# A change to a kernel

A Trainium2 kernel in Tile. Each change is traced through the code before it is run; then its result is given, and at the end why.

## The inputs

From the reference program:

~~~python
D_MODEL = 1024
BATCH = 1
SEQ = 1024
DEPTH = 1
DA_HEADS = 4
DA_QK_DIM = 64
DA_V_DIM = 2 * DA_QK_DIM
DA_QK_WIDTH = DA_HEADS * 2 * DA_QK_DIM
DA_WIDTH = DA_HEADS * DA_V_DIM
DN_HEADS = 4
DN_K_DIM = 128
DN_V_DIM = 128
DN_WIDTH = DN_HEADS * DN_V_DIM
DN_QKV_WIDTH = DN_HEADS * (2 * DN_K_DIM + DN_V_DIM)
CONV_WIDTH = 4
CHUNK = 64
MIX_WIDTH = DA_WIDTH + DN_WIDTH
D_FF = 4 * D_MODEL
Q_BLOCK = 128
EPS = 1e-6
IN_WIDTH = 2 * DA_QK_WIDTH + DA_WIDTH + DN_QKV_WIDTH + DN_WIDTH + 2 * DN_HEADS
SPLIT_1 = DA_QK_WIDTH
SPLIT_2 = SPLIT_1 + DA_QK_WIDTH
SPLIT_3 = SPLIT_2 + DA_WIDTH
SPLIT_4 = SPLIT_3 + DN_QKV_WIDTH
SPLIT_5 = SPLIT_4 + DN_WIDTH
SPLIT_6 = SPLIT_5 + DN_HEADS
kernel_name = "hymba_diffattn_gdn_sqrelu"
_drawn_inputs = setup_inputs
def setup_inputs(seed: int = 0) -> dict:
    key = jax.random.key(seed)
    ks = jax.random.split(key, 20)
    f32 = jnp.float32
    nrm = lambda k, shape, s: jax.random.normal(k, shape, f32) * s
    dt = jnp.exp(jax.random.uniform(ks[12], (DEPTH, DN_HEADS), f32, math.log(1e-3), math.log(1e-1)))
    return {
        "x": jax.random.normal(ks[0], (BATCH, SEQ, D_MODEL), f32),
        "norm1_w": 1.0 + nrm(ks[1], (DEPTH, D_MODEL), 0.02),
        "w_in": nrm(ks[2], (DEPTH, D_MODEL, IN_WIDTH), D_MODEL ** -0.5),
        "lambda_q1": nrm(ks[3], (DEPTH, DA_QK_DIM), 0.1),
        "lambda_k1": nrm(ks[4], (DEPTH, DA_QK_DIM), 0.1),
        "lambda_q2": nrm(ks[5], (DEPTH, DA_QK_DIM), 0.1),
        "lambda_k2": nrm(ks[6], (DEPTH, DA_QK_DIM), 0.1),
        "q_norm_w": 1.0 + nrm(ks[7], (DEPTH, DA_QK_DIM), 0.02),
        "k_norm_w": 1.0 + nrm(ks[8], (DEPTH, DA_QK_DIM), 0.02),
        "da_out_norm_w": 1.0 + nrm(ks[9], (DEPTH, DA_V_DIM), 0.02),
        "conv_w": nrm(ks[10], (DEPTH, CONV_WIDTH, DN_QKV_WIDTH), CONV_WIDTH ** -0.5),
        "A_log": jnp.log(jax.random.uniform(ks[11], (DEPTH, DN_HEADS), f32, 1.0, 16.0)),
        "dt_bias": dt + jnp.log(-jnp.expm1(-dt)),
        "dn_out_norm_w": 1.0 + nrm(ks[13], (DEPTH, DN_V_DIM), 0.02),
        "w_out": nrm(ks[14], (DEPTH, MIX_WIDTH, D_MODEL), MIX_WIDTH ** -0.5),
        "norm2_w": 1.0 + nrm(ks[15], (DEPTH, D_MODEL), 0.02),
        "w_up": nrm(ks[16], (DEPTH, D_MODEL, D_FF), D_MODEL ** -0.5),
        "w_down": nrm(ks[17], (DEPTH, D_FF, D_MODEL), D_FF ** -0.5),
    }
def setup_inputs(seed=0):
    import zlib
    import numpy as np
    out = dict(_drawn_inputs(seed))
    spreads = {}
    factors = {'lambda_q1': 4.156,
     'lambda_k1': 3.019,
     'lambda_q2': 8.0,
     'q_norm_w': 5.334,
     'k_norm_w': 5.876,
     'da_out_norm_w': 5.063,
     'dn_out_norm_w': 7.342,
     'norm2_w': 3.504}
    for name, (base, spread) in spreads.items():
        noise = np.random.default_rng([zlib.crc32(name.encode()), seed]).standard_normal(out[name].shape)
        drawn = base * np.exp(spread * noise) if base else spread * noise
        out[name] = __import__('jax').numpy.asarray(drawn.astype(out[name].dtype))
    for name, factor in factors.items():
        out[name] = (out[name] * factor).astype(out[name].dtype)
    return out
~~~

## The kernel

This version passes the check below. Parts that the changes do not touch are left out, as marked.

~~~python
import math
from contextlib import ExitStack
import concourse.bass as bass
import concourse.tile as tile
from concourse import mybir
from concourse.masks import make_identity
from concourse._compat import with_exitstack
F32 = mybir.dt.float32
F32R = mybir.dt.float32r
BF16 = mybir.dt.bfloat16
AF = mybir.ActivationFunctionType
ALU = mybir.AluOpType
AX = mybir.AxisListType
PSUM = bass.MemoryType.PSUM
DRAM = bass.MemoryType.DRAM
P = 128
SEQ = 1024
DM = 1024
KB = DM // P
NT = SEQ // P
HEADS = 4
DQK = 64
FF = 4096
EPS = 1e-6
LAM_INIT = 0.8 - 0.6 * math.exp(0.0)
UC = 260
MARGIN = 0.25
SCAN_START = 18000.0
MIX_T = 5000.0
MIX_A = 2500.0
DMA_T = 2500.0
AHEAD = 2
class Interleave:
    HOP = 180.0
    def __init__(self):
        self.now, self.held, self.queue, self.turns, self.streams, self.count = 0.0, {}, {}, {}, [], 0
    def add(self, prio, gen, delay=0.0, res=None):
        self.streams.append([prio, self.count, gen, self.now + delay, res])
        self.count += 1
        self.streams.sort(key=lambda x: x[:2])
    def pe(self, ns):
        self.now += ns
    def slot(self, eng, t, ns):
        busy = self.queue.setdefault(eng, [])
        busy[:] = [iv for iv in busy if iv[1] > self.now]
        for a, b in busy:
            if t + ns <= a:
                break
            t = max(t, b)
        busy.append((t, t + ns))
        busy.sort()
        return t + ns
    def chain(self, *ops, start=None):
        t = self.now if start is None else start
        prev = None
        for eng, ns in ops:
            t = self.slot(eng, t + (self.HOP if eng != prev else 0.0), ns)
            prev = eng
        return t + self.HOP + MARGIN * (t - (self.now if start is None else start))
    def hold(self, res, until):
        self.held[res] = until
    def bank(self, name, n=2, at=0.0):
        res = None
        while res != (name, self.turns.get(name, 0) % n):
            res = (name, self.turns.get(name, 0) % n)
            yield at, res
        self.turns[name] = self.turns.get(name, 0) + 1
        self.held[res] = 1e12
        return res
    def run(self):
        while self.streams:
            at = [max(x[3], self.held.get(x[4], 0.0)) for x in self.streams]
            i = next((i for i, t in enumerate(at) if t <= self.now), None)
            if i is None:
                self.now = min(at)
                continue
            x = self.streams[i]
            try:
                x[3], x[4] = next(x[2])
            except StopIteration:
                self.streams.remove(x)
def act(n, accum=False):
    return "S", 55.0 + 0.83 * n + (93.0 if accum else 0.0)
def vec(n, extra=0.0):
    return "V", 68.0 + 1.045 * n + extra
def powr(n):
    return "G", 180.0 + 285.0 * n
# ... lines 88 to 94 left out
):
    nc = tc.nc
    V, S, G, T = nc.vector, nc.scalar, nc.gpsimd, nc.tensor
# ... lines 98 to 103 left out
    const = ctx.enter_context(tc.tile_pool(name="const", bufs=1))
    dram = ctx.enter_context(tc.tile_pool(name="dram", bufs=1, space=DRAM))
    hpool = ctx.enter_context(tc.tile_pool(name="hpool", bufs=1))
    wctx = ctx.enter_context(ExitStack())
    wpool = wctx.enter_context(tc.tile_pool(name="wpool", bufs=1, side="right"))
    whpool = wctx.enter_context(tc.tile_pool(name="whpool", bufs=1, side="right"))
    FORMS = {"wraw": (wpool, [P, 2 * UC], F32, 2), "wL0": (wpool, [P, KB * UC], F32R, 1),
# ... lines 111 to 114 left out
    def laid(tag):
        if tag in ahead:
            return ahead.pop(tag)
        pool, shape, dt, bufs = FORMS[tag]
        return pool.tile(shape, dt, tag=tag, name=tag, bufs=bufs)
    def staged(tag):
        turns[tag] += 1
        return laid(f"{tag}{1 - turns[tag] % 2}")
    smalls = []
    for tag in ("wraw", "wL0", 0, 1, 2, "wL1", "padL", "wH0", "nss", "nr", "nrt", 3, "wH1", "padH"):
        if tag in FORMS:
            ahead[tag] = laid(tag)
        elif tag in range(4):
            smalls.append((wpool, whpool)[tag // 3].tile([P, 32], F32, name=f"small{tag}"))
        else:
            (wpool if tag == "padL" else whpool).tile([P, 8 if tag == "padL" else 80], F32, name=tag)
    zg_d = dram.tile([NT, P, 512], F32, name="zg_d")
    park_d = dram.tile([HEADS, NT, P, 5, P], F32, name="park_d")
    mixn_d = dram.tile([NT, P, 512], F32, name="mixn_d")
    mixa_d = dram.tile([NT, P, 512], F32, name="mixa_d")
    fsx_d = dram.tile([P, 1024], F32, name="fsx_d")
    fsg_d = dram.tile([P, 1024], F32, name="fsg_d")
    qk_d = dram.tile([2, 2, NT, P, 2, 2, P], F32, name="qk_d")
    v_d = dram.tile([2, NT, P, 2, P], F32, name="v_d")
    acc_d = dram.tile([NT, P, DM], F32, name="acc_d")
    ud = {i: dram.tile([FF // 512, P, 2, 512], F32, name=f"ud{i}") for i in range(1, 8)}
    hH = hpool.tile([P, KB, SEQ], F32R, name="hH")
    hL = hpool.tile([P, KB, SEQ], F32R, name="hL")
    def load_unit(src, ranges, k0=0, nk=KB, eng=None, rp=None):
# ... lines 144 to 149 left out
        for k in range(0, nk, st):
            raw = rp.tile([P, 2 * UC], F32, tag="wraw", name="wraw", bufs=8) if rp else laid("wraw")
# ... lines 152 to 159 left out
    def mm3(ps, lh, ll, rh, rl, n):
        for k in range(n):
            T.matmul(ps, lh(k), rh(k), start=(k == 0), stop=False)
            T.matmul(ps, lh(k), rl(k), start=False, stop=False)
            T.matmul(ps, ll(k), rh(k), start=False, stop=(k == n - 1))
    def nat(ps, tb, w, c0, c1, k0=0, nk=KB):
        wh, wl = w
        sl = slice(tb * P, (tb + 1) * P)
        mm3(ps, lambda k: hH[:, k0 + k, sl], lambda k: hL[:, k0 + k, sl],
            lambda k: wh[:, k, c0:c1], lambda k: wl[:, k, c0:c1], nk)
    def trn(ps, w, c0, hf):
        wh, wl = w
        sl = slice(hf * 512, (hf + 1) * 512)
        mm3(ps, lambda k: wh[:, k, c0:c0 + P], lambda k: wl[:, k, c0:c0 + P],
            lambda k: hH[:, k, sl], lambda k: hL[:, k, sl], KB)
    ident = const.tile([P, P], F32, name="ident")
    make_identity(nc, ident)
    neghalf = const.tile([P, 32], F32, name="neghalf")
    V.memset(neghalf, -0.5)
    poshalf = const.tile([P, 4], F32, name="poshalf")
    V.memset(poshalf, 0.5)
    def rstd(o, ss, scale, eps, pool, tag, n):
        t = pool.tile([P, n], F32, tag=tag, name=tag) if pool else laid(tag)
        V.tensor_scalar(t, ss, scale, eps, ALU.mult, ALU.add)
        G.tensor_tensor(o, t, neghalf[:, :n], ALU.pow)
    def to_hT(src, tb, psp, tag, k0=0, nk=KB, keep=None):
        sl = slice(tb * P, (tb + 1) * P)
        for g in range(0, nk, 4):
            ps = psp.tile([P, 512], F32, tag=tag, name="ps_tr")
            for j in range(4):
                T.transpose(ps[:, j * P:(j + 1) * P], src[:, (g + j) * P:(g + j + 1) * P], ident)
            psv = ps.rearrange("p (k t) -> p k t", k=4)
            ks = slice(k0 + g, k0 + g + 4)
            if keep is not None:
                S.copy(keep, psv)
            S.copy(hH[:, ks, sl], psv)
            V.tensor_tensor(hL[:, ks, sl], psv, hH[:, ks, sl].bitcast(F32), ALU.subtract)
    def normed(dst, src, wb, pool):
        sq = pool.tile([P, DM], F32, tag="nsq", name="nsq", bufs=1)
        ss = pool.tile([P, 2], F32, tag="nss", name="nss", bufs=2)
        S.activation(sq, src, AF.Square, accum_out=ss[:, 0:1])
        r = pool.tile([P, 1], F32, tag="nr", name="nr", bufs=2)
        rstd(r, ss[:, 0:1], 1.0 / DM, EPS, pool, "nrt", 1)
        V.scalar_tensor_tensor(dst, src, r, wb, ALU.mult, ALU.mult)
    pctx = ctx.enter_context(ExitStack())
    pj = pctx.enter_context(tc.tile_pool(name="pj", bufs=2, space=PSUM))
    p1ctx = ctx.enter_context(ExitStack())
    ph = p1ctx.enter_context(tc.tile_pool(name="ph", bufs=2, space=PSUM, side="right"))
    pm = p1ctx.enter_context(tc.tile_pool(name="pm", bufs=2, space=PSUM, side="right"))
    pt_ = p1ctx.enter_context(tc.tile_pool(name="pt_", bufs=2, space=PSUM, side="right"))
    spctx = ExitStack()
    sp = spctx.enter_context(tc.tile_pool(name="sp", bufs=1, reuse_waits="tile"))
    n1ctx = ExitStack()
    n1 = n1ctx.enter_context(tc.tile_pool(name="n1", bufs=1, side="right"))
    ab = const.tile([P, NT, 8], F32, name="ab")
    w1b = n1.tile([P, DM], F32, name="w1b")
    v4 = lambda t: t.rearrange("p (c d) -> p c d", d=P)
    def load_x(tb, parts=1):
        xt = n1.tile([P, DM], F32, tag="xt", name="xt", bufs=4)
        for i in range(parts):
            c = slice(i * DM // parts, (i + 1) * DM // parts)
            x_last[0] = nc.sync.dma_start(xt[:, c], x2[tb * P:(tb + 1) * P, c])
        return xt
    x_last = [None]
    def z_unit(u):
        ops = [staged(t).rearrange("p (k c) -> p k c", k=KB) for t in ("wH", "wL")]
        raws = []
        for k in range(0, KB, 2):
            raw = n1.tile([P, 2 * UC], F32, tag="wraw", name="wraw", bufs=8).rearrange("p (k c) -> p k c", k=2)
            nc.sync.dma_start(raw, w_in_v[:, k:k + 2, 3072 + UC * u:3072 + UC * (u + 1)])
            raws.append(raw)
        return ops, raws
    xt0 = load_x(0, 2)
    w1r = n1.tile([KB, P], F32, name="w1r")
# ... lines 234 to 238 left out
    w1c = n1.tile([P, KB], F32, name="w1c")
    hF = n1.tile([P, KB, P], F32, name="hF")
    def z_part(tb, u, ps, ks):
        (wh, wl), raws = wz[u]
        sl = slice(tb * P, (tb + 1) * P)
        for k in ks:
            if tb == 0:
                T.matmul(ps[:, :UC], hF[:, k, :], raws[k // 2][:, k % 2, :], start=(k == 0), stop=(k == KB - 1))
                continue
            T.matmul(ps[:, :UC], hH[:, k, sl], wh[:, k, :], start=(k == 0), stop=False)
            T.matmul(ps[:, :UC], hH[:, k, sl], wl[:, k, :], start=False, stop=False)
            T.matmul(ps[:, :UC], hL[:, k, sl], wh[:, k, :], start=False, stop=(k == KB - 1))
    def z_gate(tb, u, ps):
        n = UC if u == 0 else 252
        th = n1.tile([P, UC], F32, tag="zth", name="zth", bufs=2)
        S.activation(th[:, :n], ps[:, :n], AF.Tanh, scale=0.5)
        zg = n1.tile([P, UC], F32, tag="zg", name="zg", bufs=2)
        V.scalar_tensor_tensor(zg[:, :n], th[:, :n], 1.0, ps[:, :n], ALU.add, ALU.mult)
        if u == 1:
            V.tensor_copy(ab[:, tb, :], ps[:, 252:260])
        nc.sync.dma_start(zg_d[tb, :, UC * u:UC * u + n], zg[:, :n])
    def z_round(u, i):
        S.copy(wz[u][0][0][:, 2 * i:2 * i + 2], wz[u][1][i])
    def z_rest(u, i):
        wh, wl = [x[:, 2 * i:2 * i + 2] for x in wz[u][0]]
        V.tensor_tensor(wl, wz[u][1][i], wh.bitcast(F32), ALU.subtract)
    def z_bank():
        return pj.tile([P, 512], F32, tag="pj", name="ps_z")
    hns_ = {}
    def z_norm(tb):
        if tb < NT:
            hns_[tb] = n1.tile([P, DM], F32, tag="hn", name="hn", bufs=2)
            normed(hns_[tb], xts.pop(tb) if tb in xts else load_x(tb), w1b, n1)
    with tc.manual_schedule(engines={T.engine, V.engine, S.engine}):
        ps = ph.tile([P, 512], F32, tag="ph", name="ps_w")
# ... lines 274 to 278 left out
        sq = n1.tile([P, DM], F32, tag="nsq", name="nsq", bufs=1)
        ss = n1.tile([P, 2], F32, tag="nss", name="nss", bufs=2)
# ... lines 281 to 284 left out
        r0 = n1.tile([P, 1], F32, tag="nr", name="nr", bufs=2)
# ... lines 286 to 289 left out
        hn0 = n1.tile([P, DM], F32, tag="hn", name="hn", bufs=2)
        pts = []
        for i, c in enumerate(cuts):
            V.tensor_scalar(hn0[:, c], xt0[:, c], r0, None, ALU.mult)
            pts.append(pt_.tile([P, 512], F32, tag="pt", name="ps_tr"))
# ... lines 295 to 326 left out
    ones = n1.tile([P, P], F32, name="ones")
    V.memset(ones, 1.0)
    identb = const.tile([P, P], BF16, name="identb")
    V.tensor_copy(identb, ident)
    tri = sp.tile([P, P], F32, name="tri")
    G.affine_select(tri, ones, pattern=[[1, P]], compare_op=ALU.is_ge, fill=0.0,
                    base=0, channel_multiplier=-1)
    caus_f = n1.tile([P, P], F32, name="caus_f")
# ... lines 335 to 337 left out
    caus = const.tile([P, P], BF16, name="caus")
# ... lines 339 to 341 left out
    rows = n1.tile([50, P], F32, name="rows")
# ... lines 343 to 346 left out
    pv = const.tile([P, 50], F32, name="pv")
    ps = ph.tile([P, 512], F32, tag="ph", name="ps_pv")
    T.transpose(ps[:, :50], rows, ident[:50, :50])
    V.tensor_copy(pv, ps[:, :50])
    qw = const.tile([P, 1], F32, name="qw")
    V.tensor_scalar(qw, pv[:, 48:49], DQK ** -0.5, None, ALU.mult)
    kw = pv[:, 49:50]
    lamt = n1.tile([P, 4, DQK], F32, name="lamt")
    for i, lv in enumerate((lambda_q1, lambda_k1, lambda_q2, lambda_k2)):
        nc.sync.dma_start(lamt[:, i, :], lv.partition_broadcast(P))
    lamp = n1.tile([P, 2, DQK], F32, name="lamp")
    lamv = lamt.rearrange("p (a b) d -> p a b d", b=2)
    V.tensor_tensor(lamp, lamv[:, :, 0, :], lamv[:, :, 1, :], ALU.mult)
    lams = n1.tile([P, 2], F32, name="lams")
    V.tensor_reduce(lams, lamp, axis=AX.X, op=ALU.add)
    S.activation(lams, lams, AF.Exp)
    nlam = const.tile([P, 1], F32, name="nlam")
    V.tensor_tensor(nlam, lams[:, 1:2], lams[:, 0:1], ALU.subtract)
    V.tensor_scalar(nlam, nlam, -LAM_INIT, None, ALU.add)
    dawb = const.tile([P, P], F32, name="dawb")
    nc.sync.dma_start(dawb, da_out_norm_w.partition_broadcast(P))
    V.tensor_scalar(dawb, dawb, 1.0 - LAM_INIT, None, ALU.mult)
    dnwb = sp.tile([P, P], F32, name="dnwb")
# ... lines 370 to 373 left out
    c32 = lambda name: sp.tile([P, 32], F32, name=name)
    beta, gg, neg_eg, eg, elast, ediff = (c32(n) for n in ("beta", "gg", "neg_eg", "eg", "elast", "ediff"))
    alog = sp.tile([P, 4], F32, name="alog")
    nc.sync.dma_start(alog, A_log.partition_broadcast(P))
    dtb = sp.tile([P, 4], F32, name="dtb")
# ... lines 379 to 385 left out
    ea = sp.tile([P, 4], F32, name="ea")
    S.activation(ea, alog, AF.Exp)
    n32 = lambda name: sp.tile([P, 32], F32, name=name)
# ... lines 389 to 405 left out
    gghr = sp.tile([P, 32], F32R, name="gghr")
    gglr = sp.tile([P, 32], F32R, name="gglr")
# ... lines 408 to 410 left out
    ps = ph.tile([P, 512], F32, tag="ph", name="ps_g")
    T.matmul(ps[:, 0:32], tri, gg, start=True, stop=True)
    T.matmul(ps[:, 32:64], ones, gg, start=True, stop=True)
    cg = sp.tile([P, 64], F32, name="cg")
# ... lines 415 to 422 left out
    sf = s1ctx.enter_context(tc.tile_pool(name="sf", bufs=1, reuse_waits="tile", side="right"))
    sa = s1ctx.enter_context(tc.tile_pool(name="sa", bufs=1, reuse_waits="tile", side="right"))
    ones_s = sf.tile([P, P], F32, name="ones_s")
    G.memset(ones_s, 1.0)
    gt_f = sf.tile([P, P], F32, name="gt_f")
    G.affine_select(gt_f, ones_s, pattern=[[-1, P]], compare_op=ALU.is_gt, fill=0.0,
                    base=0, channel_multiplier=1)
    gt_r = sf.tile([P, P], F32R, name="gt_r")
    V.tensor_copy(gt_r, gt_f)
    blk = sf.tile([P, P], F32, name="blk")
# ... lines 433 to 435 left out
    def ta(name, bufs, dt=F32):
        return sa.tile([P, 512], dt, tag=name, name=name, bufs=bufs)
    ssq, ssk, rq, bp, kds, vsc = smalls + [sp.tile([P, 32], F32, name=n) for n in ("kds", "vsc")]
    def dn_proj(kind):
        base = 1536 + 512 * kind
        for pr in range(2):
            w = load_unit(w_in_v, [(base + 256 * pr, 256)], eng=V)
            for hl in range(2):
                h = 2 * pr + hl
                u = 4 * kind + h
                cp = sa.tile([P, 1028], F32, tag="cp", name="cp", bufs=2)
                G.memset(cp[:, 0:3], 0.0)
                for hf in range(2):
                    ps = pj.tile([P, 512], F32, tag="pj", name="ps_dn")
# ... lines 450 to 465 left out
    def skew(gen):
        prev = None
        for it in gen:
            if prev is not None:
                yield prev
            prev = it
        yield prev
    def park(h, hf, slot, src):
        nc.sync.dma_start(park_d[h, 4 * hf:4 * hf + 4, :, slot, :].rearrange("c p d -> p c d"), v4(src))
    def cols4(t, h, hf):
        return t[:, 8 * h + 4 * hf:8 * h + 4 * hf + 4]
    def bc_col(t):
        return t.unsqueeze(2).broadcast_to([P, 4, P])
    def bc_mask(t):
        return t.unsqueeze(1).broadcast_to([P, 4, P])
    def transposed(src):
        ps = pt_.tile([P, 512], F32, tag="pt", name="ps_t")
        for c in range(4):
            T.transpose(ps[:, c * P:(c + 1) * P], src[:, c * P:(c + 1) * P], ident)
        return ps
    def gram(l, r):
        ps = pm.tile([P, 512], F32, tag="pm", name="ps_m")
        for c in range(4):
            cs = slice(c * P, (c + 1) * P)
            T.matmul(ps[:, cs], l[:, cs], r[:, cs], start=True, stop=True)
        return ps
    dts = {}
    for h in range(HEADS):
        for hf in range(2):
# ... lines 495 to 497 left out
            pse = ph.tile([P, 512], F32, tag="ph", name="ps_e")
            T.matmul(pse, gt_r, rh, start=True, stop=False)
            T.matmul(pse, gt_r, rl, start=False, stop=True)
            dtm = sa.tile([P, 512], F32, name=f"dtm{h}{hf}")
# ... lines 502 to 504 left out
    fx = sf.tile([P, 1024], F32, name="fx")
    fg = sf.tile([P, 1024], F32, name="fg")
    ft = sf.tile([P, 256], F32, name="ft")
# ... lines 508 to 523 left out
    for h, hf, y, th in skew(dn_proj(1)):
# ... lines 525 to 533 left out
        sk = sp.tile([P, 4], F32, tag="sk", name="sk", bufs=2)
        V.tensor_scalar(sk, cols4(ssk, h, hf), 4.0 * EPS, None, ALU.add)
        r2 = sp.tile([P, 4], F32, tag="r2", name="r2", bufs=2)
# ... lines 537 to 539 left out
        L = sp.tile([P, 512], F32, tag="lw", name="lt", bufs=10)
# ... lines 541 to 553 left out
    for i in range(2):
        gb = sf.tile([P, 512], F32, name=f"gb{i}")
        G.memset(gb, 0.0)
        gbs.append(gb)
    W = {}
    def horner(hs, hf):
        pb, z = {}, {}
        for h in hs:
# ... lines 562 to 566 left out
            z[h] = sp.tile([P, 512], F32, tag="lw", name="W", bufs=10)
            V.transpose(z[h], gb)
        for h in hs:
            ps = ph.tile([P, 512], F32, tag="ph", name="ps_p")
# ... lines 571 to 573 left out
            pb[h] = sf.tile([P, 512], F32, tag="pb", name="pb", bufs=2)
            V.tensor_tensor(v4(pb[h])[:, :, 0:96], v4(ps)[:, :, 0:96], bc_mask(blk)[:, :, 0:96], ALU.mult)
        for m in (96, 64, 32):
            for h in hs:
                ps = ph.tile([P, 512], F32, tag="ph", name="ps_h")
# ... lines 579 to 607 left out
    for _ in inverse:
# ... lines 609 to 620 left out
    left = dict(reuse_waits="tile")
    s2ctx = ExitStack()
    pA = s2ctx.enter_context(tc.tile_pool(name="pA", bufs=1, space=PSUM, **left))
    pB = s2ctx.enter_context(tc.tile_pool(name="pB", bufs=1, space=PSUM, **left))
    sb = s2ctx.enter_context(tc.tile_pool(name="sb", bufs=1, **left))
# ... lines 626 to 628 left out
    ae = actx.enter_context(tc.tile_pool(name="ae", bufs=4, **right))
    dctx = ctx.enter_context(ExitStack())
    ap = dctx.enter_context(tc.tile_pool(name="ap", bufs=1, **right))
    sdctx = ExitStack()
    sd = sdctx.enter_context(tc.tile_pool(name="sd", bufs=1, **right))
    px = qctx.enter_context(tc.tile_pool(name="px", bufs=2, space=PSUM, **right))
    scctx = ctx.enter_context(ExitStack())
    qsc = scctx.enter_context(tc.tile_pool(name="qsc", bufs=1, space=PSUM, **right))
# ... lines 637 to 640 left out
    HF = (slice(0, 64), slice(64, 128))
    MM, TR = 219.0, 110.0
    def unit_time(eng="G", rate=1230.0):
        done = []
        for i in range(4):
            start = flow.now if i < 2 else done[i - 2]
            done.append(flow.chain(("S", 520.0), (eng, rate), start=start + DMA_T))
        return done
    def scan():
        St = {}
        psA = pA.tile([P, 512], F32, name="ps_A")
        PA = {h: psA[:, h * P:(h + 1) * P] for h in range(HEADS)}
        def load(c):
            pka = sb.tile([P, HEADS, 3, P], F32, tag="pka", name="pka", bufs=2)
            for h in range(HEADS):
                nc.sync.dma_start(pka[:, h], park_d[h, c, :, 0:3, :])
            return pka
        nxt = load(0)
        for c in range(NT):
            pk, rr_, yy = nxt, {}, {}
            if c > 0:
                for h in range(HEADS):
                    T.matmul(PA[h], pk[:, h, 0, :], St[h], start=True, stop=True)
                for h in range(HEADS):
                    i = cidx(h, c)
                    rr_[h] = sb.tile([P, P], F32, tag="sr", name="sr", bufs=4)
# ... lines 667 to 675 left out
            y4 = sb.tile([P, 512], F32, tag="sy", name="sy", bufs=2)
# ... lines 677 to 686 left out
            if c < NT - 1:
                for h in range(HEADS):
                    i = cidx(h, c)
                    Sn = sb.tile([P, P], F32, tag=f"S{h}", name=f"S{h}", bufs=2)
# ... lines 691 to 699 left out
    def scan_out(c, Sold, yy):
        pkb = {}
        for h in range(HEADS):
            pkb[h] = sb.tile([P, 2, P], F32, tag="pkb", name="pkb", bufs=5)
            nc.sync.dma_start(pkb[h], park_d[h, c, :, 3:5, :])
        zgt = sb.tile([P, 512], F32, tag="zgt", name="zgt", bufs=1)
# ... lines 706 to 708 left out
        oc = sb.tile([P, 512], F32, tag="oc", name="oc", bufs=2)
        so = sb.tile([P, 4], F32, tag="so", name="so", bufs=2)
        osq = sb.tile([P, P], F32, tag="osq", name="osq", bufs=1)
        yield flow.now + 2500, "pB"
        if c > 0:
            o1 = pB.tile([P, 512], F32, tag="pB", name="ps_o1")
# ... lines 715 to 720 left out
        o2 = pB.tile([P, 512], F32, tag="pB", name="ps_o2")
# ... lines 722 to 730 left out
        f = sb.tile([P, 4], F32, tag="of", name="of", bufs=2)
# ... lines 732 to 741 left out
        if c == NT - 1:
            s2ctx.close()
            spctx.close()
            mp = ctx.enter_context(tc.tile_pool(name="mp", bufs=1, **left))
# ... lines 746 to 748 left out
            pools["a2"] = bctx.enter_context(tc.tile_pool(name="a2", bufs=1, **left))
            pools["be"] = bctx.enter_context(tc.tile_pool(name="be", bufs=2, **left))
            pools["rsc"] = scctx.enter_context(tc.tile_pool(name="rsc", bufs=1, space=PSUM, **right))
            state["scan"] = True
    def row_tile(name):
        return pools["mp"].tile([P, DM], F32, tag="row", name=name, bufs=8)
    def prefetch_x(after):
        if state["scan"] and state["xs"] < NT:
            tb = state["xs"]
            state["xs"] += 1
            with tc.issue_after(after.ins):
                nc.sync.dma_start(accs[tb], x2[tb * P:(tb + 1) * P, :])
    late, accs = [], {}
    def da_turns():
        for i in range(4 * NT):
# ... lines 764 to 768 left out
            pt = px.tile([P, 512], F32, tag="px", name="ps_qkt")
            T.transpose(pt[:, 0:P], qn[:, 0:P], ident)
            T.transpose(pt[:, P:2 * P], qn[:, P:2 * P], ident)
            qa = sd.tile([P, 2, 256], F32R, tag="qa", name="qa", bufs=2)
# ... lines 773 to 784 left out
    def da_units():
        todo = [(g, kind) for g in range(2) for kind in (1, 0, 2)]
        def unit_w(i):
            g, kind = todo[i]
            return load_unit(w_in_v, [(512 * kind + 256 * g, 256)]), unit_time()
# ... lines 790 to 792 left out
        for i, (g, kind) in enumerate(todo):
            (wh, wl), wt = w
            for tb in range(NT):
                if tb == 0:
                    if i + 1 < len(todo):
                        w = unit_w(i + 1)
                    else:
# ... lines 800 to 802 left out
                ps = pj.tile([P, 512], F32, tag="pj", name="ps_qk")
                for k in range(KB):
# ... lines 805 to 807 left out
                    if k % 2 == 1:
                        flow.pe(6 * TR)
                        if k < KB - 1:
                            yield wt[k // 2 + 1], None
                while len(late) > 1:
                    yield flow.now + 50, None
                qn = sd.tile([P, 256], F32, tag="qn", name="qn", bufs=3)
# ... lines 815 to 820 left out
                else:
                    S.copy(qn, ps[:, :256])
                    sq = sd.tile([P, 256], F32, tag="qsq", name="qsq", bufs=1)
                    G.tensor_tensor(sq, qn, qn, ALU.mult)
                    sn = sd.tile([P, 4], F32, tag="sn", name="sn", bufs=2)
                    V.tensor_reduce(sn, sq.rearrange("p (a d) -> p a d", d=DQK), axis=AX.X, op=ALU.add)
                    rn = sd.tile([P, 4], F32, tag="rn", name="rn", bufs=2)
# ... lines 828 to 842 left out
    def load_head(h, pool):
        KS = []
        for m in range(2):
            k = pool.tile([P, SEQ], F32R, tag=f"KS{m}", name=f"KS{m}")
            nc.sync.dma_start(k.bitcast(F32).rearrange("p (b t) -> p b t", t=P),
                              qk_d[h // 2, 1, :, :, m, h % 2, :].rearrange("b p t -> p b t"))
            KS.append(k)
        return KS
    def load_v(h, pool):
        vt = pool.tile([P, NT, P], F32, tag="vt", name="vt")
        nc.sync.dma_start(vt, v_d[h // 2, :, :, h % 2, :].rearrange("t p e -> p t e"))
        return vt
    def load_q(h, tb):
        qa = ap.tile([P, 2, P], F32R, tag="qa", name="qa", bufs=2)
        qb = ap.tile([P, 2, P], F32R, tag="qb", name="qb", bufs=2)
        src = qk_d[h // 2, 0, tb, :, :, h % 2, :]
        nc.sync.dma_start(qa.bitcast(F32), src)
        nc.sync.dma_start(qb[HF[0]].bitcast(F32), src[HF[1]])
        nc.sync.dma_start(qb[HF[1]].bitcast(F32), src[HF[0]])
        return qa, qb
# ... lines 863 to 865 left out
    def scores():
# ... lines 867 to 872 left out
        for u, (h, tb) in enumerate(order):
# ... lines 874 to 888 left out
            if q is None:
                q = load_q(h, tb)
                yield flow.now + 3000, None
            while len(ready) > (AHEAD if state["scan"] else 0):
                yield flow.now + 100, None
            KS, vt = heads[h]
# ... lines 895 to 898 left out
            pe, ssum = [], ap.tile([P, 2], F32, tag="ssum", name="ssum", bufs=4)
            mx = ap.tile([P, 2], F32, tag="mx", name="mx", bufs=4)
            for m in range(2):
# ... lines 902 to 907 left out
                sc = sc.tile([P, 1024], F32, tag="sc", name="ps_sc")
# ... lines 909 to 920 left out
                e = ep.tile([P, SEQ], F32, tag="pexp", name="pexp")
# ... lines 922 to 927 left out
            ri = ap.tile([P, 2], F32, tag="ri", name="ri", bufs=4)
            V.reciprocal(ri, ssum)
            cf = ap.tile([P, 1], F32, tag="cf", name="cf", bufs=4)
            V.scalar_tensor_tensor(cf, ssum[:, 0:1], nlam, ri[:, 1:2], ALU.mult, ALU.mult)
            V.scalar_tensor_tensor(pe[0][:, :n], pe[1][:, :n], cf, pe[0][:, :n], ALU.mult, ALU.add)
            t = flow.chain(vec(10), vec(1, 60), vec(n, 100), start=t - flow.HOP)
            if u + 1 < len(order) and order[u + 1][0] // 2 < state["da"]:
                q = load_q(*order[u + 1])
            ready.append((h, tb, pe[0], ri, vt, t))
    def values():
        for _ in order:
# ... lines 939 to 942 left out
            for g in range(0, tb + 1, 4):
                r = yield from flow.bank("px")
                ng = min(4, tb + 1 - g)
                pt = px.tile([P, 512], F32, tag="px", name="ps_at")
                for j in range(ng):
                    T.transpose(pt[:, j * P:(j + 1) * P], pe[:, (g + j) * P:(g + j + 1) * P], ident)
                at = ap.tile([P, 512], F32, tag="at", name="at", bufs=2)
# ... lines 950 to 957 left out
            po = px.tile([P, 512], F32, tag="px", name="ps_o")
# ... lines 959 to 961 left out
            om = ap.tile([P, P], F32, tag="om", name="om", bufs=2)
            sq = ap.tile([P, P], F32, tag="osq2", name="osq2", bufs=1)
            so = ap.tile([P, 1], F32, tag="so2", name="so2", bufs=2)
            S.copy(om, po[:, :P])
            S.activation(sq, om, AF.Square, scale=ri[:, 0:1], accum_out=so)
            f = ap.tile([P, 1], F32, tag="of2", name="of2", bufs=2)
# ... lines 968 to 979 left out
    def turn(src, t, tb, k0, keep=None):
        r = yield from flow.bank("px", at=t)
        to_hT(src, tb, px, "px", k0, 4, keep)
        flow.pe(4 * TR)
        t = flow.chain(*[act(512)] * (1 if keep is None else 2), vec(512))
        flow.hold(r, t)
        landed[tb, k0] = t
    stored = {}
    def mixed_at(t):
        return max(stored[t]) if len(stored.get(t, ())) == HEADS else 1e12
    loads = []
    def mix_loads():
        while not (pre and state["scan"]):
            yield flow.now + 200, None
        for i in range(2 * NT):
            t = tiles[i % NT]
            while i >= 2 + state["mixed"] or (i >= NT and mixed_at(t) > flow.now):
                yield flow.now + 50, None
            mt = pools["a2"].tile([P, 512], F32, tag="mt", name="mt", bufs=2)
            nc.sync.dma_start(mt, (mixn_d if i < NT else mixa_d)[t])
            loads.append((mt, flow.now + (MIX_T if i < NT else MIX_A), t, 4 if i < NT else 0))
    def mixed():
# ... lines 1002 to 1013 left out
        pools["tp"] = tp = tpctx.enter_context(tc.tile_pool(name="tp", bufs=1, **left))
        for i in range(3):
            T_ops.append([tp.tile([P, 4, 512], F32R, tag=f"T{i}{x}", name=f"T{i}{x}") for x in "hl"])
        pools["uz"] = tpctx.enter_context(tc.tile_pool(name="uz", bufs=1, **left))
        pools["te"] = te = tctx.enter_context(tc.tile_pool(name="te", bufs=1, **left))
        pools["w2b"] = te.tile([P, DM], F32, name="w2b1")
        nc.sync.dma_start(pools["w2b"], norm2_w.partition_broadcast(P))
        xz = qctx.enter_context(tc.tile_pool(name="xz", bufs=1, space=PSUM, **right))
        banks["X0"] = xz.tile([P, 2, 512], F32, name="X0")
        banks["Y"] = xz.tile([P, 2, 512], F32, name="Y")
        state["free"] = True
    def outproj():
        while not (state["proj"] and state["scan"]):
            yield flow.now + 200, None
        aw = dctx.enter_context(tc.tile_pool(name="aw", bufs=1, **right))
        w2b0 = aw.tile([P, DM], F32, name="w2b0")
        pools["pf"] = pf = pfctx.enter_context(tc.tile_pool(name="pf", bufs=2, space=PSUM, **left))
        def half(kh, w, n, tb):
# ... lines 1032 to 1034 left out
            ps = pf.tile([P, 512], F32, tag="pf", name="ps_op")
# ... lines 1036 to 1048 left out
        def norm2(tb, pos):
            w2b = pools["w2b"] if state["free"] else w2b0
            hn = ae.tile([P, SEQ], F32, tag="pexp", name="hn2")
# ... lines 1052 to 1111 left out
        ups["ua1"] = tpctx.enter_context(tc.tile_pool(name="ua1", bufs=1, **left))
        banks["X1"] = qctx.enter_context(tc.tile_pool(name="pl", bufs=1, space=PSUM, **left)).tile(
# ... lines 1114 to 1117 left out
    def split(dst, src):
        S.copy(dst[0], src)
        V.tensor_tensor(dst[1], src, dst[0].bitcast(F32), ALU.subtract)
    def keep(tb):
        kept[tb] = row_tile("kept").rearrange("p (h k c) -> p h k c", h=2, k=4)
    def turn_b(hn, t, tb):
        sl = slice(tb * P, (tb + 1) * P)
        for i in range(2):
            r = yield from flow.bank("px", at=t)
            p = px.tile([P, 512], F32, tag="px", name="ps_tr")
# ... lines 1128 to 1139 left out
        def first():
            V.tensor_tensor(s1, s2, s1, ALU.subtract)
            S.copy(hH[:, k2, sl], s2)
        def second():
            V.tensor_tensor(hL[:, k2, sl], s2, hH[:, k2, sl].bitcast(F32), ALU.subtract)
            V.tensor_tensor(s2, s2, t1, ALU.subtract)
        held_back.append((first, second, lambda: split(T2, s2), lambda: V.tensor_tensor(t4, t4, s2, ALU.subtract),
                          lambda: split(T3, s1), lambda: split(T4, t4)))
    def backs():
        while len(normed_at) < NT:
            d = next((d for d in sorted(hns) if hns[d][1] <= flow.now), None)
            if d is None or not state["free"]:
# ... lines 1152 to 1159 left out
                normed_at[d] = landed[tiles[d], 4]
            else:
                yield from turn_b(hn, t, tiles[d])
                normed_at[d] = flow.now
    def feed():
        while len(kept) == 4 and len(raws) < 4 and 4 + len(raws) in normed2:
            i = len(raws)
            t = row_tile("raw").rearrange("p (k c) -> p k c", k=4)
            c = 256 * (i // 2)
            nc.sync.dma_start(t, w_up_v[:, (k1, k2)[i % 2], c:c + 256])
            raws.append(t)
    def first_ops(g):
        ops = []
        for tag, ks in (("wH", k1), (("wL", "wH")[g], k2)):
            o = staged(tag)
            o = o[:, :2048].rearrange("p (a k c) -> p a k c", a=2, k=4)
            for p in range(2):
                raw = laid("wraw")[:, :512]
                raw = raw.rearrange("p (k c) -> p k c", k=4)
                cs = slice(p * P, p * P + P)
                nc.sync.dma_start(raw, w_up_v[:, ks, 512 * g + p * P:512 * g + p * P + P])
                split((o[:, 0, :, cs], o[:, 1, :, cs]), raw)
            ops.append((o[:, 0], o[:, 1]))
        return ops
    def prod_up(ps, op, p, h, start, stop):
        cs = slice(p * P, p * P + P)
        for k in range(4):
            T.matmul(ps, op[0][:, k, cs], h[0][:, k, :], start=start and k == 0, stop=False, skip_group_check=True)
            T.matmul(ps, op[0][:, k, cs], h[1][:, k, :], start=False, stop=False, skip_group_check=True)
            T.matmul(ps, op[1][:, k, cs], h[0][:, k, :], start=False, stop=stop and k == 3, skip_group_check=True)
            yield k
    H_OPS = {1: (hH[:, k1, tok1], hL[:, k1, tok1]), 2: (hH[:, k2, tok1], hL[:, k2, tok1]),
             3: (hH[:, k2, tok2], hL[:, k2, tok2]), 5: (hH[:, k1, tok2], hL[:, k1, tok2])}
    def up_first():
        while not state["free"] or len([d for d in normed_at if d < 4]) < 4:
            yield flow.now + 50, None
        wu, wt = pools["wu"]
        yield max(normed_at[d] for d in range(4)), None
        for g in range(2):
            for i in range(2):
                if i == 0:
                    bank = [banks[f"X{g}"][:, p] for p in range(2)]
                elif g == 0:
                    bank = [banks["Y"][:, p] for p in range(2)]
                else:
                    while len(normed_at) < NT:
                        yield flow.now + 50, None
                    bank = banks["Z"] = [px.tile([P, 512], F32, tag="px", name=f"Z{p}") for p in range(2)]
                for p in range(2):
                    yield wt[2 * i + p], None
                    for k in prod_up(bank[p], wu[i], p, H_OPS[i + 1], True, i == 1):
                        flow.pe(680)
                        if k < 3:
                            yield flow.now, None
                    if (g, i, p) == (0, 1, 0):
                        while not state["out"]:
                            yield flow.now + 50, None
                        with tc.issue_after(normed_by[0].ins):
                            ahead = first_ops(1), unit_time("V", 610.0)
            if g == 0:
                wu, wt = ahead
    def read_first():
        a0 = pools["uz"].tile([P, 2, 512], F32, tag="ua0", name="ua0")
        S.copy(a0, banks["X0"])
        V.tensor_tensor(a0, a0, banks["Y"], ALU.add)
        act2(a0)
        nc.sync.dma_start(ud[1][0], a0)
        u[0] = {"a": a0}
    def act2(t, src=None):
        S.activation(t, t if src is None else src, AF.Relu)
        S.activation(t, t, AF.Square)
    pre = []
    flow.add(0, scan(), SCAN_START)
    flow.add(2, values())
    flow.add(3, scores())
    flow.add(1.6, da_turns())
    flow.add(4, da_units())
    flow.add(1.4, mix_loads())
    flow.add(1.5, mixed())
    flow.add(5, outproj())
    with tc.manual_schedule(engines={T.engine}):
        flow.run()
    feed()
    assert len(raws) == 4
    seam = ctx.enter_context(ExitStack())
    seam.enter_context(tc.manual_schedule(engines={T.engine, V.engine, S.engine}))
    actx.close()
    wctx.close()
    octx = ctx.enter_context(ExitStack())
    octx.enter_context(tc.tile_pool(name="pad", bufs=1, **right)).tile([P, 40], F32, name="pad")
    op_ = octx.enter_context(tc.tile_pool(name="op", bufs=1, **right))
    for name, side, tags in (("ur0", left, []), ("up0", right, ["ud", "c", "s3"]),
                             ("up1", right, ["b", "s4"])):
        pool = (tpctx if side is left else octx).enter_context(tc.tile_pool(name=name, bufs=1, **side))
        ups.update((tag, pool) for tag in tags)
        if not tags:
            ur0 = pool.tile([P, 4, 512], F32, name="ur0")
    ups["ua0"] = pools["uz"]
    X = [banks["X0"], banks["X1"]]
    Y, Z = banks["Y"], banks["Z"]
    H_OPS.update({6: T_ops[0], 7: T_ops[1], 4: T_ops[2]})
    NG = FF // 512
    CH = {1: "a", 2: "b", 5: "c", 6: "c", 3: "b", 7: "c", 4: "d"}
    WS = {5: ("c", "c", "d", ALU.add), 6: ("c", "c", "a", ALU.subtract), 3: ("b", "b", "c", ALU.subtract),
          7: ("c", "d", "c", ALU.subtract)}
    w = {0: dict(zip("abcd", raws))}
    def load_w(g, names):
        if g < NG:
            u.setdefault(g, {})
            for n in names:
                i = "abcd".index(n)
                c = 512 * g + 256 * (i // 2)
                t = row_tile("raw").rearrange("p (k c) -> p k c", k=4)
                nc.sync.dma_start(t, w_up_v[:, (k1, k2)[i % 2], c:c + 256])
                w.setdefault(g, {})[n] = t
    def operand(src):
        o = [op_.tile([P, 4, 256], F32R, tag="op", name="op", bufs=5) for _ in range(2)]
        split(o, src)
        return o
    def u_tile(g, n):
        tag = f"ua{g % 2}" if n == "a" else "ud" if n == "d" else n
        u[g][n] = ups[tag].tile([P, 2, 512], F32, tag=tag, name=tag, bufs=2 if n == "d" else 1)
        return u[g][n]
    puts = [[]]
    def put(g, n, i):
        puts[-1].append((ud[i][g], u[g][n]))
    def flush(keep):
        while len(puts) > keep:
            for d, t in puts.pop(0):
                nc.sync.dma_start(d, t)
    early = {}
    def combine(g, i):
        dst, l, r, op = WS[i]
        V.tensor_tensor(w[g][dst], w[g][l], w[g][r], op)
    def rounded(g, i):
        early[g, i] = [op_.tile([P, 4, 256], F32R, tag="op", name="op", bufs=5) for _ in range(2)]
        S.copy(early[g, i][0], w[g][CH[i]])
    def rest(g, i):
        o = early[g, i]
        V.tensor_tensor(o[1], w[g][CH[i]], o[0].bitcast(F32), ALU.subtract)
    def held(stage, tbs=range(4)):
        for i in tbs:
            held_back[i][stage]()
    held(0, [0, 1])
    held(1, [0, 1])
    held(2, [0, 1])
    combine(0, 5)
    rounded(0, 5)
    held(0, [2, 3])
    held(1, [2])
    rest(0, 5)
    held(1, [3])
    read_first()
    combine(0, 6)
    rounded(0, 6)
    combine(0, 3)
    held(2, [2, 3])
    rest(0, 6)
    combine(0, 7)
    held(3)
    def product(g, i):
        if i in WS and (g, i) not in early:
            combine(g, i)
        x, last = X[g % 2], g == NG - 1
        if i == 2:
            bank = Z
        elif i in (3, 5):
            bank = [Y[:, p] for p in range(2)]
        elif i == 4 and last:
            x = X[1 - g % 2]
            bank = [x[:, p] for p in range(2)]
        else:
            bank = [x[:, p] for p in range(2)]
        o = early.pop((g, i), None) or (operand(w[g][CH[i]]) if g > 1 or i > 2 else None)
        for p in range(2) if o else ():
            for _ in prod_up(bank[p], o, p, H_OPS[i], i in (1, 2, 5) or (i == 4 and last), i in (2, 3, 4)):
                pass
        t = u[g]
        if i == 1:
            S.copy(u_tile(g, "a"), x)
        elif i == 2:
            for p in range(2):
                V.tensor_tensor(t["a"][:, p], t["a"][:, p], bank[p], ALU.add)
            act2(t["a"])
            put(g, "a", 1)
        elif i == 5:
            S.copy(u_tile(g, "d"), Y)
        elif i == 6:
            S.copy(u_tile(g, "c"), x)
        elif i == 3:
            V.tensor_tensor(t["c"], t["c"], Y, ALU.add)
            act2(t["c"])
            V.tensor_tensor(u_tile(g, "s3"), t["a"], t["c"], ALU.subtract)
            put(g, "s3", 7)
        elif i == 7:
            V.tensor_tensor(t["d"], t["d"], x, ALU.add)
            if last:
                S.copy(u_tile(g, "b"), x)
            act2(t["d"])
            put(g, "d", 4)
            V.tensor_tensor(t["c"], t["c"], t["d"], ALU.add)
            put(g, "c", 5)
            V.tensor_tensor(t["a"], t["c"], t["a"], ALU.subtract)
            put(g, "a", 6)
        else:
            if last:
                V.tensor_tensor(t["b"], t["b"], x, ALU.add)
                act2(t["b"])
            else:
                act2(u_tile(g, "b"), x)
            put(g, "b", 2)
            V.tensor_tensor(u_tile(g, "s4"), t["b"], t["a"], ALU.subtract)
            put(g, "s4", 3)
    manual = ctx.enter_context(ExitStack())
    todo = [(0, 7), (1, 5), (0, 4)]
    for g in range(1, NG - 1):
        todo += [(g, 6), (g + 1, 1), (g, 3), (g + 1, 2), (g, 7), (g + 1, 5), (g, 4)]
    todo += [(NG - 1, i) for i in (6, 3, 7, 4)]
    load_w(1, "cdab")
    def step(g, i):
        puts.append([])
        product(g, i)
        flush(2)
    rounded(0, 3)
    step(0, 5)
    rest(0, 3)
    held(4)
    rounded(0, 7)
    step(0, 6)
    rest(0, 7)
    held(5)
    for g, i in ((1, 1), (1, 2), (0, 3)):
        step(g, i)
    seam.close()
    manual.enter_context(tc.manual_schedule(engines={T.engine}))
    for g, i in todo:
        step(g, i)
        if i == 7:
            load_w(g + 2, "ab")
        elif i == 4:
            load_w(g + 2, "cd")
    octx.close()
    ur = ctx.enter_context(tc.tile_pool(name="ur", bufs=1, **right))
    bankA = [X[0][:, 0], X[0][:, 1]] + Z
    bankB = [X[1][:, 0], X[1][:, 1], Y[:, 0], Y[:, 1]]
    views = [x[:, ks, ts] for ts, ks in ((tok1, k1), (tok1, k2), (tok2, k1), (tok2, k2)) for x in (hH, hL)]
    w_dn = w_down[0].rearrange("(s g h q p) c -> p s g h q c", p=P, q=2, h=2, g=2)
    NK = FF // 2048
    lo, hi = slice(0, 512), slice(512, 1024)
    turn_of = [0]
    for tb in tiles:
        accs[tb] = row_tile("acc")
    urs = [ur0] + [ur.tile([P, 4, 512], F32, name=f"ur{i}") for i in range(1, 4)]
    wds = [{} for _ in range(NK)]
    W_AT = dict(a=(0, lo), b=(0, hi), d=(1, hi), c=(1, lo))
    halves = [(kg, i, s) for kg in range(NK) for i in (1, 5, 6, 3, 7, 2, 4) for s in range(2)]
    def dn_raw(kg, n, s):
        h, cs = W_AT[n]
        if n == "c":
            t = ur.tile([P, 4, 512], F32, tag=f"c{s}", name="dw")
        else:
            t = pools["tp"].tile([P, 4, 512], F32, tag=f"T{'abd'.index(n)}{'hl'[s]}", name="dw")
        for g in range(2):
            ins = nc.sync.dma_start(t[:, 2 * g:2 * g + 2], w_dn[:, 2 * kg + s, g, h, :, cs])
        wds[kg].setdefault(n, []).append(t)
        return ins
    def u_raw(m):
        if m < len(halves):
            kg, i, s = halves[m]
            g0 = 4 * kg + 2 * s
            return nc.sync.dma_start(urs[max(m - 1, 0) % 4].rearrange("p (g q) t -> p g q t", g=2),
                                     ud[i][g0:g0 + 2].rearrange("g p q t -> p g q t"))
    def load_acc():
        for tb in tiles:
            nc.sync.dma_start(accs[tb], acc_d[tb])
    def split4(dst, src):
        for j in (0, 2):
            split([x[:, j:j + 2] for x in dst], src[:, j:j + 2])
# ... lines 1438 to 1477 left out
        def both(dst, l, r):
            for s in range(2):
                V.tensor_tensor(wd[dst][s], wd[l][s], wd[r][s], ALU.subtract)
# ... lines 1481 to 1501 left out
_INS = ['x', 'norm1_w', 'w_in', 'lambda_q1', 'lambda_k1', 'lambda_q2', 'lambda_k2', 'q_norm_w', 'k_norm_w',
        'da_out_norm_w', 'conv_w', 'A_log', 'dt_bias', 'dn_out_norm_w', 'w_out', 'norm2_w', 'w_up', 'w_down']
_OUTS = [((1, 1024, 1024), 'float32')]
def kernel(**inputs):
# ... lines 1506 to 1512 left out
    for name in _INS:
        a = _np.ascontiguousarray(inputs[name])
        arrays[f"in_{name}_dram"] = a
        args.append(nc.dram_tensor(f"in_{name}_dram", a.shape, _mybir.dt.from_np(a.dtype), kind="ExternalInput").ap())
    for i, (shape, dtype) in enumerate(_OUTS):
        dt = _mybir.dt.from_np(_np.dtype(dtype))
        args.append(nc.dram_tensor(f"out_{i}_dram", shape, dt, kind="ExternalOutput").ap())
    with _tile.TileContext(nc, schedule_with_timeline_sim=True) as tc:
        tile_hymba_layer(tc, *args)
    r = _run(nc, [arrays], core_ids=[0])
    got = tuple(r.results[0][f"out_{i}_dram"] for i in range(len(_OUTS)))
    return got[0]
~~~

## The check

Each version is built for the chip and then run in the instruction-level simulator with its race detector on. The run must end, and the outputs must be finite and agree with the reference within bounds. A version can fail by a data race, a semaphore race, a deadlock, NaN or inf, wrong values, a read of memory that it has not written, or a refusal by the build. The simulator fills memory that was never written with NaN and refuses most reads of bytes that still belong to an earlier tile. Tile gives a tile its slot at its first write; tiles of one tag take their slots in the order in which the code first writes them, while other ready work may be reordered; a deadlock over slots is found when the kernel is built. The race detector takes semaphore waits and drains, with what follows from them, as order. Queue order serves between TensorE's matmuls and transposes, except in the row-tile case below; on another engine it does not order a compute instruction's write after an earlier compute instruction's read, whatever the distance. It also counts as data races, when nothing orders them, two engines on one PSUM bank and 32-partition quadrant, reads included; two matmuls from different row tiles of one tiling mode into one bank and quadrant; and two Pool instructions in which different Q7 cores both read or both write the same 16 partitions, the cores being counted from each operand's start partition. A wait on an engine's compute instruction covers its earlier compute instructions. Most reads of SBUF or PSUM bytes last written under another tensor's name are refused, padding included.

## Change 1, to the kernel above

~~~diff
--- before.py
+++ after.py
@@ -1272,8 +1272,15 @@
                 t = row_tile("raw").rearrange("p (k c) -> p k c", k=4)
                 nc.sync.dma_start(t, w_up_v[:, (k1, k2)[i % 2], c:c + 256])
                 w.setdefault(g, {})[n] = t
+    SHIFTS = (0, 1, 2, 3, 4, 5, 6, 8, 10, 12, 14, 16, 20, 24, 28, 32, 40, 48, 56, 64, 72, 80, 96, 112)
+    made = [0]
+    def op_pair():
+        n, k = made[0], len(SHIFTS)
+        made[0] += 1
+        return [op_.tile([P, 1152], F32R, tag="op", name="op", bufs=5)[:, s:s + 1024].rearrange("p (k c) -> p k c", k=4)
+                for s in (SHIFTS[n % k], SHIFTS[(7 * n + 3) % k])]
     def operand(src):
-        o = [op_.tile([P, 4, 256], F32R, tag="op", name="op", bufs=5) for _ in range(2)]
+        o = op_pair()
         split(o, src)
         return o
     def u_tile(g, n):
@@ -1292,7 +1299,7 @@
         dst, l, r, op = WS[i]
         V.tensor_tensor(w[g][dst], w[g][l], w[g][r], op)
     def rounded(g, i):
-        early[g, i] = [op_.tile([P, 4, 256], F32R, tag="op", name="op", bufs=5) for _ in range(2)]
+        early[g, i] = op_pair()
         S.copy(early[g, i][0], w[g][CH[i]])
     def rest(g, i):
         o = early[g, i]
~~~

### Trace

1. Hunks.
   - Hunk 1 adds `SHIFTS` (24 values, 0 to 112), the counter `made` and `op_pair()`. Tag `op` in pool `op_` goes from `[P, 4, 256]` to `[P, 1152]` F32R, still `bufs=5`. A window `[:, s:s + 1024]` is viewed as four blocks of 256. `operand` takes its pair from there.
   - Hunk 2: `rounded` takes its pair from `op_pair()` too.

2. Indices. For n=0 the pair of shifts is `SHIFTS[0]`=0 and `SHIFTS[3]`=3. For n=1 it is 1 and `SHIFTS[10]`=12. For n=12 it is 20 and `SHIFTS[87 % 24 = 15]`=32. For n=23 it is 112 and `SHIFTS[164 % 24 = 20]`=72. The largest end is 112+1024=1136, below 1152, so no window leaves its tile.

3. Are the odd shifts legal? A shift of 1 starts 4 bytes on, and F32R is a 4-byte type. The Trainium skill asks for a start at a multiple of the element size. `T.matmul(ps, op[0][:, k, cs], h[0][:, k, :], ...)` uses the window as the stationary operand, with 128 unit-step columns in SBUF. Partitions stay in dim 0 at full height. The skill states no wider boundary for F32R.

4. Who writes what is read? `split` does `S.copy(dst[0], src)`, 1024 elements into the first window, then `V.tensor_tensor(dst[1], src, dst[0].bitcast(F32), ...)` fills the second. `rounded` and `rest` do the same in two calls. `prod_up` reads k 0..3 and cs 0..127, 128..255, all inside the window. The 128 spare columns are never read, so a previous occupant's bytes there are harmless.

5. Can five slots lock up? `rounded(0, 5)` and `rounded(0, 6)` first-write two high halves, with each low half written by its `rest`. Then `rounded(0, 3)` takes a fifth slot before `step(0, 5)`. `rest(0, 3)` needs a sixth and follows `step(0, 5)`, whose matmuls free two. This is the count before the change too: a pair is still two tiles, first written in the same order. Releases depend on earlier instructions only, so no cycle.

6. Does the larger pool fit? A tile was 4·256·4 = 4096 bytes per partition; it is now 1152·4 = 4608. Five slots go from 20480 to 23040, a growth of 2560. The printed pools open at the seam on the right are `pad`, `op`, `up0` and `up1`:
   - `pad` 40·4 = 160;
   - `op` 23040;
   - `up0`: `ud` with 2 slots 8192, `c` 4096, `s3` 4096, together 16384;
   - `up1`: `b` and `s4`, 8192.
   Right total: 47776, formerly 45216.

7. The left side at the same moment, printed tiles only:
   - `const`: `ident` 512, `neghalf` 128, `poshalf` 32 (padded), `ab` 256, `identb` 256, `caus` 256, `pv` 224 (padded), `qw` 32, `nlam` 32, `dawb` 512, together 2240;
   - `hH` and `hL`: 2·8·1024·4 = 65536;
   - `mp`: `row` with 8 slots of 4096 = 32768;
   - `tp`: six `[P, 4, 512]` tiles of 8192 = 49152;
   - `uz` (`ua0`) 4096, `ua1` 4096, `ur0` 8192.
   Sum 166080. With the old right side this is 211296.

8. The limit. The Trainium skill gives 224 KiB active per partition on trn2 with 16 KiB reserved for DMA descriptors, about 208 KiB usable: about 212,800. The old total leaves about 1,500 bytes. The new total is 166080 + 47776 = 213856, over by about 1,000. Without padding in `const` (2144) it is 213760, still over by about 900.

9. Are all these pools really open together? `tp` is used later by `dn_raw`, and `ua0` and `ua1` are used by `u_tile` throughout. `row` tiles hold weights and `accs`. `ur0` is entered in `tpctx` just before the products. `octx.close()` comes only after the whole `todo` loop. So nothing counted can have gone, and unseen tiles could only add.

10. Cross-check on the limit: just before the seam the right holds four 8320-byte weight tiles, `wraw` 4160, `smalls` 512, `padL` 32, `padH` 320, a few small statistics tiles, and `ae` of 16384. With the left 157888 before `ur0`, that is about 212.8 thousand bytes, right at the limit of about 212,800. The passing layout thus looks tuned to that limit. The lines of `kernel` that make the builder object are left out, so a smaller descriptor reserve cannot be ruled out.

11. Weighing. Indices, alignment, initialisation and slot order close. The space sum does not: the `op` growth of 2560 exceeds the about 1,500 bytes left, on every schedule and before anything runs. The forecast is a build refusal for lack of SBUF space; the remaining doubt is the exact reserve.

Verdict before the run: the build refuses it (chance of passing: 24 in 100).

### Result

The version was refused by the build.

~~~text
ValueError: Not enough space for pool "up1" with 8 kb per partition, max_allocated=0 in MemoryType.SB. There was 7 kb per partition left
  Pool allocated at kernel.py:1253
  line 1528, in kernel: tile_hymba_layer(tc, *args)
~~~

## Trying a fix

Steps 6 to 8 already found this. Pool "up1" needs 8 kb for `b` and `s4`; the message's 7 kb left agrees with their overrun of about 1,000 bytes. Narrowing `op` supplies the space without touching any pool's lifetime, tile count or slot count.

~~~diff
--- before.py
+++ after.py
@@ -1273,10 +1273,10 @@
                 nc.sync.dma_start(t, w_up_v[:, (k1, k2)[i % 2], c:c + 256])
                 w.setdefault(g, {})[n] = t
-    SHIFTS = (0, 1, 2, 3, 4, 5, 6, 8, 10, 12, 14, 16, 20, 24, 28, 32, 40, 48, 56, 64, 72, 80, 96, 112)
+    SHIFTS = (0, 1, 2, 3, 4, 5, 6, 8, 10, 12, 14, 16, 20, 24, 28, 32, 36, 40, 44, 48, 52, 56, 60, 64)
     made = [0]
     def op_pair():
         n, k = made[0], len(SHIFTS)
         made[0] += 1
-        return [op_.tile([P, 1152], F32R, tag="op", name="op", bufs=5)[:, s:s + 1024].rearrange("p (k c) -> p k c", k=4)
+        return [op_.tile([P, 1088], F32R, tag="op", name="op", bufs=5)[:, s:s + 1024].rearrange("p (k c) -> p k c", k=4)
                 for s in (SHIFTS[n % k], SHIFTS[(7 * n + 3) % k])]
     def operand(src):
~~~

Five slots shrink from 23040 to 21760 bytes, saving 1280 against the roughly 1,000 missing; the total becomes 212576, under the limit of about 212,800 by about 250. `SHIFTS` keeps 24 distinct values, and the largest window ends at 64+1024=1088, exactly the tile's width. Slot order is unchanged and `octx.close()` still precedes `ur`. Remaining risks are unseen tiles in the margin and a rule on odd F32R starts that the first refusal hid; both look small. Chance of passing: 85 in 100.

The patched version passed the check.

The pass confirms that the narrower slots fit and that the odd F32R starts build and run in the simulator (the patched version was not run on a chip). It does not confirm the margin of about 250 bytes, since part of the allocations is left out. The patch cures the fault. It adds no order; it gives up the shifts above 64 and adds 36, 44, 52 and 60.

## Why change 1 failed

A pool must fit in what the open pools on both sides leave free. The message shows that a pool must fit in the space left. That both sides share this space is inferred: the printed count leaves about 7,200 bytes before `up1`, which agrees with the message's 7 kb. The figure of about 208 KiB usable per partition rests on the Trainium skill's SBUF page. Before the change, `op` slots of 4096 bytes kept the printed pools within it, with about 1,500 bytes to spare in the printed count.

On a chip. The build refuses this version, so no program exists and nothing reaches a chip.

The trace in hindsight. The forecast was right, and steps 6 to 8 decided it. Step 2 is false where it says "for n=1 it is 1 and `SHIFTS[10]`=12": `SHIFTS[10]` is 14, and 12 is `SHIFTS[9]`. The bound of 1136 is unaffected. The result settles step 10's open door: a smaller descriptor reserve did not make room. That step also rested on `FORMS` entries and on `kernel` lines that are partly left out. The patched version's pass bears out step 3: the odd starts are accepted by the build.

To carry over. When a tag's tiles are widened, multiply the growth by `bufs`. Then, at each pool entered while that tag's pool is open, its own included, add up every pool open on both sides, in bytes, against the about 208 KiB usable per partition.
